# A change to a kernel

A Trainium2 kernel in Tile. Each change is traced through the code before it is run; then its result is given, and at the end why.

## The inputs

From the reference program:

~~~python
D_MODEL = 2048
BATCH = 1
SEQ = 256
DEPTH = 1
DEC_BATCH = 8
DEC_SEQ = 1
PAST_LEN = 2048
PAGE_SIZE = 128
D_MIX = D_MODEL
D_A = D_MIX // 2
D_B = D_MIX - D_A
H_A = 4
DK = D_A // H_A
DV = D_A // H_A
G_B = 8
CONV_W = 3
D_FF = 5504
CHUNK = 64
GATE_CAP = 15.0
EPS = 1e-6
D_IN_TOT = 4 * D_A + 2 * H_A + 3 * D_B
kernel_name = "hymba_mlstm_shortconv_macaron_step"
_drawn_inputs = setup_inputs
def setup_inputs(seed: int = 0) -> dict:
    key = jax.random.key(seed)
    ks = iter(jax.random.split(key, 32))
    f32 = jnp.float32
    def nrm(shape, scale):
        return jax.random.normal(next(ks), shape, f32) * scale
    def gain(shape):
        return 1.0 + nrm(shape, 0.05)
    b_in = jax.random.normal(next(ks), (DEPTH, H_A), f32) * 0.1
    b_fg = 3.0 + jax.random.normal(next(ks), (DEPTH, H_A), f32) * 0.1
    return {
        "x_prompt": nrm((BATCH, SEQ, D_MODEL), 1.0),
        "x_sample": nrm((DEC_BATCH, DEC_SEQ, D_MODEL), 1.0),
        "state_mlstm_C": nrm((DEPTH, DEC_BATCH, H_A, DK, DV), 0.1),
        "state_mlstm_n": nrm((DEPTH, DEC_BATCH, H_A, DK), 0.1),
        "state_mlstm_m": nrm((DEPTH, DEC_BATCH, H_A), 1.0),
        "state_conv": nrm((DEPTH, DEC_BATCH, CONV_W - 1, D_B), 1.0),
        "norm_ffn1": gain((DEPTH, D_MODEL)),
        "ffn1_gate": nrm((DEPTH, D_MODEL, D_FF), D_MODEL ** -0.5),
        "ffn1_up": nrm((DEPTH, D_MODEL, D_FF), D_MODEL ** -0.5),
        "ffn1_down": nrm((DEPTH, D_FF, D_MODEL), D_FF ** -0.5),
        "norm_mix": gain((DEPTH, D_MODEL)),
        "w_in": nrm((DEPTH, D_MODEL, D_IN_TOT), D_MODEL ** -0.5),
        "b_gates": jnp.concatenate([b_in, b_fg], axis=-1),
        "conv_w": nrm((DEPTH, CONV_W, D_B), CONV_W ** -0.5),
        "conv_b": nrm((DEPTH, D_B), 0.02),
        "norm_mlstm": gain((DEPTH, D_A)),
        "norm_conv": gain((DEPTH, D_B)),
        "w_out": nrm((DEPTH, D_MIX, D_MODEL), D_MIX ** -0.5),
        "norm_ffn2": gain((DEPTH, D_MODEL)),
        "ffn2_gate": nrm((DEPTH, D_MODEL, D_FF), D_MODEL ** -0.5),
        "ffn2_up": nrm((DEPTH, D_MODEL, D_FF), D_MODEL ** -0.5),
        "ffn2_down": nrm((DEPTH, D_FF, D_MODEL), D_FF ** -0.5),
        "norm_final": gain((D_MODEL,)),
    }
def setup_inputs(seed=0):
    import zlib
    import numpy as np
    out = dict(_drawn_inputs(seed))
    spreads = {}
    factors = {'conv_b': 4.82, 'norm_mlstm': 3.775, 'norm_ffn2': 3.65}
    for name, (base, spread) in spreads.items():
        noise = np.random.default_rng([zlib.crc32(name.encode()), seed]).standard_normal(out[name].shape)
        drawn = base * np.exp(spread * noise) if base else spread * noise
        out[name] = __import__('jax').numpy.asarray(drawn.astype(out[name].dtype))
    for name, factor in factors.items():
        out[name] = (out[name] * factor).astype(out[name].dtype)
    return out
~~~

## The kernel

This version passes the check below. Parts that the changes do not touch are left out, as marked.

~~~python
from contextlib import ExitStack
import concourse.bass as bass
import concourse.tile as tile
from concourse import mybir
from concourse.masks import make_identity
from concourse._compat import with_exitstack
F32 = mybir.dt.float32
F32R = mybir.dt.float32r
F16 = mybir.dt.float16
AF = mybir.ActivationFunctionType
ALU = mybir.AluOpType
D = 2048
KB = D // 128
SEQ = 256
NS = 8
T = SEQ + NS
DFF = 5504
NFB = DFF // 128
HALVES = (range(0, 22), range(22, NFB))
DA = 1024
NH = 4
HD = 256
EPS = 1e-6
CAP = 15.0
WK = 8
WARM = 29
SW, SX, S3 = 2.0**14, 2.0**8, 2.0**8
SA = {"1": 2.0**9, "2": 2.0**7}
SEEN = 16
SUMS = (2.0**20, 2.0**60)
SQUARES = (2.0, 2.0**29)
NSTAT = 320
SPANS = [slice(128, T), slice(0, 128)]
BRANCHING = [getattr(mybir.EngineType, e) for e in ("SP", "Activation", "PE", "DVE")]
# ... lines 35 to 41 stand in the diff
PAIR_RATIO, TOKEN_RATIO = 2.0**6, 2.0**16
V_N1, V_MIX, V_N2, V_FIN = 0, 16, 32, 48
V_ML, V_NC, V_CB, V_CW = 64, 72, 80, 88
NV = 112
Q, K, V, O, GB, GC, XC = (8 * i for i in range(7))
def head_blocks(hd):
    return [p + 2 * hd + i for p in (Q, K, V) for i in range(2)]
def conv_blocks(cb):
    return [GC + cb, XC + cb, GB + cb]
MIX_ORDER = "h0 c0 h1 c1 c2 h2 c3 c4 h3 c5 c6 c7 o0 o1 o2 o3 o4 o5 o6 o7".split()
def mix_blocks(item):
    n = int(item[1])
    return {"h": head_blocks, "c": conv_blocks, "o": lambda ob: [O + ob]}[item[0]](n)
def down_order(pairs, n):
    order = []
    for p in range(-(-n // 2)):
        if p in pairs:
            for c in range(2):
                order += [("seven", p, c), ("one", 2 * p + 2 + c), ("rest", 2 * p + c)]
        elif p - 1 not in pairs:
            order += [("one", db) for db in range(2 * p, min(2 * p + 2, n))]
    return order
def weight_plan(a, apart=None):
    plan = []
    def add(key, src, n, m=128):
        parts = -(-n // WK)
        cut = [n * i // parts for i in range(parts + 1)]
        for k0, k1 in zip(cut, cut[1:]):
            plan.append((key, src[:, k0:k1, :], k1 - k0, m, 1))
    def ffn(layer, first):
        gu, d = a[f"w{layer}gu"], a[f"w{layer}d"]
        for half, blocks in enumerate(HALVES):
            for j in blocks:
                if j >= first and (apart is None or j not in apart[layer]):
                    add((layer, "g", j), gu[j, 0], KB)
                    add((layer, "u", j), gu[j, 1], KB)
            pairs = SEVEN_DOWN[layer][half] if apart else ()
            b0, b1 = blocks[0], blocks[-1] + 1
            for kind, db, *_ in down_order(pairs, KB):
                if kind != "seven":
                    k0 = b0 + KB if kind == "rest" else b0
                    add((layer, "d", half, db), d[db][:, k0:b1, :], b1 - k0)
    four = a["w1gu"][0:2].rearrange("j g p k m -> p (j g) k m")
    for k0, nk, j0, nj in FIRST:
        plan.append(("four", four[:, j0 : j0 + nj, k0 : k0 + nk, :], nj * nk, 128, nj))
    ffn("1", 2)
    add("gates", a["wg"], KB, 64)
    for item in MIX_ORDER:
        for b in mix_blocks(item):
            add(("in", b), a["win"][b], KB)
    half = KB // 2
    for k0 in (0, half):
        for db in range(2):
            add(("out", db), a["wout"][db][:, k0 : k0 + half], half)
    for db in range(2, KB):
        add(("out", db), a["wout"][db], KB)
    ffn("2", 0)
    return plan
def hymba_step(tc: tile.TileContext, a: dict):
    nc = tc.nc
    with tc.tile_pool(name="shared", bufs=1) as pool:
        bad = pool.tile([1, 1], mybir.dt.int32, name="bad")
        ident = pool.tile([128, 128], F32, name="ident")
        beyond = pool.tile([128, SEQ], F32, name="beyond")
        shared = (ident, beyond)
        step(tc, a, shared, bad)
        again = nc.values_load(
            bad, engines=BRANCHING, min_val=0, max_val=1,
            skip_runtime_bounds_check_because="a comparison writes 0 or 1",
        )
        with tc.If(again == 0, preferred_fallthrough_block=False, label="held") as held:
            pass
        with held.Else():
            step(tc, a, shared)
@with_exitstack
def step(ctx: ExitStack, tc: tile.TileContext, a: dict, shared, bad=None):
    nc = tc.nc
    ident, beyond = shared
    PSUM = bass.MemoryType.PSUM
    half_size = bad is not None
    PART = F16 if half_size else F32R
# ... lines 123 to 129 stand in the diff
    hpool = ctx.enter_context(tc.tile_pool(name="hpool", bufs=1))
    xpool = ctx.enter_context(tc.tile_pool(name="xpool", bufs=1))
    wpool = ctx.enter_context(tc.tile_pool(name="wpool", bufs=3))
    tmp = ctx.enter_context(tc.tile_pool(name="tmp", bufs=2))
    psum = ctx.enter_context(tc.tile_pool(name="psum", bufs=4, space=PSUM))
    vecs = const.tile([128, NV], F32, name="vecs")
    h = []
    hpair = []
    for kb in range(0, KB, 2):
        t = hpool.tile([128, 2, T], F32, name=f"h{kb}", tag=f"h{kb}")
        hpair.append(t)
        h += [t[:, 0, :], t[:, 1, :]]
    bg = const.tile([64, 1], F32, name="bg")
    queue.dma_start(bg, a["bg"])
    ctx.enter_context(tc.manual_schedule())
    nc.scalar.dma_start(vecs, a["vecs"])
    nc.sync.dma_start(h[0], a["xt"][:, 0, :])
    if half_size:
        ones16 = const.tile([128, 128], F16, name="ones16")
        nc.vector.memset(ones16, 1.0)
    ones = const.tile([128, 128], F32, name="ones")
    nc.vector.memset(ones, 1.0)
    warm = const.tile([128, 1], F32, name="warm")
    nc.vector.memset(warm, 0.0)
    nc.scalar.copy(warm, warm)
    if half_size:
        for _ in range(WARM):
            idle = psum.tile([128, 512], F32, tag="ps", name="idle", bufs=8)
            nc.tensor.matmul(idle[:, :128], ones16, ones16, start=True, stop=True)
    zeros = const.tile([128, SEQ], F32, name="zeros")
    nc.vector.memset(zeros, 0.0)
    rs, eps = {}, {}
    for n, g in ((D, 1.0 / (sw * sx)), (D, 1.0), (HD, 1.0), (128, 1.0)):
        rs[n, g] = s = (g / (2.0 * n)) ** (1.0 / 3.0)
        eps[n, g] = const.tile([128, 1], F32, name=f"eps{n}_{g}")
        nc.vector.memset(eps[n, g], EPS / (s * s))
    gains = vecs
    if half_size:
        gains = const.tile([128, V_FIN], F32, name="gains")
    if half_size:
        make_identity(nc, ident)
        nc.gpsimd.memset(beyond, 1.0)
        nc.gpsimd.affine_select(
            beyond, beyond, pattern=[[1, SEQ]], compare_op=ALU.is_gt, fill=0.0, base=0,
            channel_multiplier=-1,
        )
    plan = weight_plan(a, SEVEN if half_size else None)
    ready = []
    def high(dst, src, scale=1.0):
# ... lines 179 to 182 left out
    def low(dst, src, hi, scale=1.0):
        hi = hi if half_size else hi.bitcast(F32)
        if half_size or not isinstance(scale, float):
            nc.vector.scalar_tensor_tensor(
                dst, src, scale, hi, op0=ALU.mult, op1=ALU.subtract
            )
        else:
            nc.vector.tensor_tensor(dst, src, hi, op=ALU.subtract)
    def fetch():
# ... lines 192 to 203 left out
        for src, (h_, l_), cols in pairs:
# ... lines 205 to 207 left out
            lows.append((l_, src, h_, sw))
        release()
        held.append((lows, (key, hi, lo, n)))
# ... lines 211 to 213 left out
    def release():
        for lows, tile_ in held:
            for x in lows:
                low(*x)
            ready.append(tile_)
        held.clear()
    seq, agenda = [0], {}
    def at(delta, fn, *args):
        agenda.setdefault(int(seq[0]) + delta, []).append((fn, args))
# ... lines 223 to 256 left out
    def prepare(pool, layer):
        gu, d = a[f"w{layer}gu"], a[f"w{layer}d"]
        jobs = []
        for half, blocks_ in enumerate(HALVES):
            jobs += [(j, gu[j, 0], gu[j, 1]) for j in SEVEN[layer] if j in blocks_]
            cut = slice(blocks_[0], blocks_[0] + KB)
            for p in SEVEN_DOWN[layer][half]:
                jobs.append((("d", half, p), d[2 * p][:, cut], d[2 * p + 1][:, cut]))
# ... lines 265 to 270 left out
        def load(j, c):
            raws[c] = raw = pool.tile([128, 4, 4, 128], F32, tag="raw", name="sraw", bufs=2)
            for g in range(2):
                blocks = sources[j][g].rearrange("p (s k) m -> p s k m", s=2)
                queue.dma_start(raw[:, 2 * g : 2 * g + 2], blocks[:, :, ks[c], :])
        def blocks(j, c):
# ... lines 277 to 285 left out
        def all_sums(j, c):
# ... lines 287 to 292 left out
            nc.vector.tensor_tensor(raw[:, 3], raw[:, 2], raw[:, 3], op=ALU.add)
            nc.vector.tensor_tensor(raw[:, 1], raw[:, 3], raw[:, 1], op=ALU.subtract)
            nc.vector.tensor_tensor(
                raw[:, 0:4:2], raw[:, 0:4:2],
                raw[:, 1].unsqueeze(1).to_broadcast([128, 2, 4, 128]), op=ALU.subtract,
# ... lines 298 to 302 left out
        for n, (j, *_) in enumerate(jobs):
            for s, fn, c in (
                (2, blocks, 0), (3, blocks_low, 0), (3, blocks, 1), (4, blocks_low, 1),
                (5, all_sums, 0), (6, sums_low, 0), (7, all_sums, 1), (8, sums_low, 1),
            ):
                steps.setdefault(8 * n + s - (3 if n == 0 else 0), []).append((fn, j, c))
            for c in range(2):
                s = -4 if n == 0 else 8 * n + (-2, 0)[c]
                steps.setdefault(s, []).append((load, j, c))
# ... lines 312 to 316 left out
    def chunk_by_seven(j, c, x, forms, banks):
# ... lines 318 to 321 left out
        left, right = slice(0, TH), slice(TH, T)
        def form(n):
            return lambda k: forms[k][:, :, n]
        work = (
            (0, p, 1, lambda k: x[k][:, :, left]), (1, p, 0, lambda k: x[k + 8][:, :, left]),
            (2, r, 0, form(3)),
        )
        if c == 1:
            work = (
                (0, q, 0, lambda k: x[k][:, :, right]), (2, q, 2, form(1)), (3, q, 1, form(0)),
                (1, p, 2, form(2)),
            )
        for n, (f, ps, col, b) in enumerate(work):
            out = ps[:, col * TH : (col + 1) * TH]
            for k in range(8):
                for term, (w, part) in enumerate(((hi, 0), (hi, 1), (lo, 0))):
# ... lines 338 to 343 left out
    def product_beside(key, x):
        tick()
        ps = bank()[:, :T]
        for k0 in range(0, KB, WK):
# ... lines 348 to 351 left out
            for k in range(0, n, 4):
                for term, (w, part) in enumerate(((hi, 0), (hi, 1), (lo, 0))):
                    for c in range(4):
                        nc.tensor.matmul(
                            ps[32 * c : 32 * c + 32], w[:, k + c, :32],
                            x[k0 + k + c][:, part, :], start=(k0 + k + term == 0),
                            stop=(k0 + k + 4 == KB and term == 2), tile_position=(0, 32 * c),
                        )
            if k0 + n < KB:
                fetch()
        return ps
    def products2(keys, x, order):
        ps = [bank()[:, :T] for _ in keys]
        k = 0
        while k < len(order):
            tick()
            for j, key in enumerate(keys):
# ... lines 369 to 382 left out
    def products_by_span(keys, x, order, spans):
# ... lines 384 to 388 left out
        for _ in range(len(ready) + len(plan)):
# ... lines 390 to 392 left out
            held[tile_[0]].append(tile_)
            fetch()
        for cols in spans:
            for key in keys:
# ... lines 397 to 399 left out
                for n_, (_, hi, lo, n) in enumerate(held[key]):
# ... lines 401 to 409 left out
    def products4(x, ahead):
# ... lines 411 to 413 left out
        for g, (k0, nk, j0, nj) in enumerate(FIRST):
# ... lines 415 to 421 left out
            for n, (w, part) in enumerate(((hi, 0), (hi, 1), (lo, 0))):
                for k in range(nk):
                    for j in range(nj):
                        nc.tensor.matmul(
                            ps[j0 + j], w[:, nk * j + k, :], x[k0 + k][:, part, :],
                            start=(k0 + k + n == 0), stop=(k0 + k == KB - 1 and n == 2),
                        )
        return ps
    def t264(tag, bufs=2, p=128):
        return tmp.tile([p, T], F32, tag=tag, name=tag, bufs=bufs)
    def split(dst, src, scale):
        high(dst[:, 0, :], src, scale)
        low(dst[:, 1, :], src, dst[:, 0, :], scale)
    stat = squares = None
    stats, norms, verdicts = [], [], []
    if half_size:
        stat = const.tile([128, NSTAT], F32, name="stat")
        nc.gpsimd.memset(stat, 2.0 * SUMS[0])
        squares = const.tile([128, 6], F32, name="squares")
        twins = const.tile([128, 2, PAIRS], F32, name="twins")
        twin = iter(range(PAIRS))
    def watch(ps, rows=None):
        if half_size:
            j, n = len(stats), ps.shape[-1]
            stats.append(j)
            for r in rows or [slice(0, 128)]:
                nc.vector.tensor_reduce(
                    stat[r, j : j + 1], ps[r, n - SEEN : n], axis=mybir.AxisListType.X,
                    op=ALU.add, apply_absolute_value=True,
                )
    def watch_norm(ssum):
        if half_size:
            j = 2 * len(norms)
            norms.append(j)
            for i, op in enumerate((ALU.min, ALU.add)):
                nc.vector.tensor_reduce(
                    squares[:, j + i : j + i + 1], ssum, axis=mybir.AxisListType.X, op=op
                )
    def judge_pairs(pairs):
        one, other = pairs[:, 0], pairs[:, 1]
        n = one.shape[-1]
        ok = tmp.tile([128, 3, n], F32, tag="okp", name="okp", bufs=1)
        nc.vector.scalar_tensor_tensor(
            ok[:, 0], one, PAIR_RATIO, other, op0=ALU.mult, op1=ALU.is_ge
        )
        nc.vector.scalar_tensor_tensor(
            ok[:, 1], other, PAIR_RATIO, one, op0=ALU.mult, op1=ALU.is_ge
        )
        nc.vector.memset(ok[:, 2], 1.0)
        nc.vector.scalar_tensor_tensor(
            ok[:, 2, :3], squares[:, 0::2], TOKEN_RATIO, squares[:, 1::2], op0=ALU.mult,
            op1=ALU.is_ge,
        )
        all_ok = const.tile([128, 1], F32, name=f"verdict{len(verdicts)}")
        nc.vector.tensor_reduce(all_ok, ok, axis=mybir.AxisListType.XY, op=ALU.min)
# ... lines 477 to 483 stand in the diff
        )
        all_ok = const.tile([128, 1], F32, name=f"verdict{len(verdicts)}")
        nc.vector.tensor_reduce(all_ok, ok, axis=mybir.AxisListType.X, op=ALU.min)
        verdicts.append(all_ok)
    def rsqrt(out, ssum, n, g=1.0, later=False):
        s = rs[n, g]
        w = ssum.shape[-1]
        narrow = w <= NS
        def part(tag):
            if narrow:
                return tmp.tile([128, NS], F32, tag=tag + "8", name=tag + "8", bufs=2)
            return t264(tag, 1)
        y = part("rs_y")
        nc.scalar.activation(
            y[:, :w], ssum, AF.Abs_reciprocal_sqrt, bias=eps[n, g], scale=1.0 / (n * s * s)
        )
        def newton():
            q = part("rs_q")
            nc.vector.scalar_tensor_tensor(
                q[:, :w], y[:, :w], -1.0, y[:, :w], op0=ALU.mult, op1=ALU.mult
            )
            nc.vector.scalar_tensor_tensor(
                q[:, :w], ssum, n * EPS, q[:, :w], op0=ALU.add, op1=ALU.mult
            )
            nc.vector.scalar_tensor_tensor(
                out, q[:, :w], 3.0 * n * s * s, y[:, :w], op0=ALU.add, op1=ALU.mult
            )
        if later:
            return newton
        newton()
    def column_sums(*src):
        ps = bank()[:, : src[0].shape[-1]]
        for i, s in enumerate(src):
            nc.tensor.matmul(ps, ones, s, start=(i == 0), stop=(i == len(src) - 1))
        return ps
    def form_blocks():
        return tmp.tile([128, 7, TH], F32, tag="y7", name="form_b", bufs=1)
    def form_sums(b):
        t = tmp.tile([128, 4, TH], F32, tag="form_t", name="form_t", bufs=FORM_BUFS)
        side.tensor_tensor(t[:, 0:2], b[:, 1:4:2], b[:, 0:2], op=ALU.subtract)
        side.tensor_tensor(t[:, 2], b[:, 3], t[:, 0], op=ALU.subtract)
        side.tensor_tensor(t[:, 3], t[:, 2], b[:, 2], op=ALU.subtract)
        return t
    def form_parts(pool, tag, t):
        x = pool.tile([128, 2, 4, TH], PART, tag=tag, name=tag)
        high(x[:, 0], t)
        at(0.5 if seq[0] == int(seq[0]) else 1, low, x[:, 1], t, x[:, 0])
        return x
    class Norm:
        def __init__(self, tag, col):
            self.tag, self.col, self.x, self.acc = tag, col, [None] * KB, None
            self.forms = []
# ... lines 536 to 538 left out
        def cut(self, kb):
# ... lines 540 to 548 left out
            else:
                high(x[:, 0, :], h[kb], gain)
                later = self.col != V_N1 and kb < KB - 1
# ... lines 552 to 556 left out
        def form(self, k):
            b = form_blocks()
            for i, kb in enumerate((k + 8, k)):
# ... lines 560 to 563 left out
            self.parts = form_sums(b)
        def form_split(self, k):
            self.forms.append(form_parts(self.fpool, f"f{k}", self.parts))
        def square(self, kb):
            new = self.acc is None
            sq = t264("acc", 1) if new else t264("sq")
            side.tensor_tensor(sq, h[kb], h[kb], op=ALU.mult)
            if new:
                self.acc = sq
            else:
                side.tensor_tensor(self.acc, self.acc, sq, op=ALU.add)
        def square_pairs(self, pool, pairs):
            for i in pairs:
# ... lines 577 to 580 left out
                else:
                    nc.vector.tensor_tensor(self.acc, self.acc, sq, op=ALU.add)
                if i == KB // 2 - 1:
                    acc = t264("acc", 1)
                    nc.vector.tensor_tensor(acc, self.acc[:, 0], self.acc[:, 1], op=ALU.add)
                    self.acc = acc
        def finish_span(self, cols, *rest):
            self.ssum = column_sums(self.acc[:, cols], *rest)
            newton = rsqrt(self.r[:, cols], self.ssum, D, later=True)
            if half_size:
                j = len(stats)
                stats.append(j)
                nc.scalar.activation(
                    t264("ta")[:, : cols.stop - cols.start], self.ssum, AF.Copy, scale=2.0**10,
# ... lines 595 to 597 left out
        def finish(self, *rest):
            self.r = t264("rstd", 1)
# ... lines 600 to 602 left out
    def ffn(layer, norm, done, start=None, end=None):
        with ExitStack() as stack:
            apool = stack.enter_context(tc.tile_pool(name=f"act_{norm.tag}", bufs=1))
            norm.fpool = fpool = stack.enter_context(
                tc.tile_pool(name=f"forms_{norm.tag}", bufs=1)
            )
            early = {}
            sevens = SEVEN[layer] if half_size else []
            def gate_up(j, which):
                return early.pop((j, which), None) or product((layer, which, j), norm.x, range(KB))
            first = True
            seven = {}
            def activated(j, i, zu, sg):
                nc.vector.tensor_tensor(zu, zu, sg, op=ALU.mult)
                act[j] = t = apool.tile([128, 2, T], PART, tag=f"a{i}", name=f"a{i}")
                high(t[:, 0, :], zu, sa[layer])
                rest = t[:, 1, :], zu, t[:, 0, :], sa[layer]
                if lag[0] and j < blocks[-1] - 2:
                    at(1.5, low, *rest)
                else:
                    low(*rest)
            def assemble(banks):
                p, q, r = (b[:, : 3 * TH].rearrange("p (n t) -> p n t", n=3) for b in banks)
                m1 = tmp.tile([128, TH], F32, tag="m1", name="m1", bufs=1)
                nc.scalar.copy(m1, p[:, 0])
                y = tmp.tile([128, 7, TH], F32, tag="y7", name="y7", bufs=1)
                def twice(v):
                    return v.unsqueeze(1).to_broadcast([128, 2, TH])
                def halves():
                    nc.vector.tensor_tensor(y[:, 0:5:4], p[:, 1:3], twice(m1), op=ALU.add)
                    nc.vector.tensor_tensor(y[:, 5:7], q[:, 1:3], twice(y[:, 4]), op=ALU.add)
                    nc.vector.tensor_tensor(y[:, 1:4:2], q[:, 0:2], y[:, 5:7], op=ALU.add)
                    nc.vector.tensor_tensor(y[:, 2], y[:, 6], r[:, 0], op=ALU.subtract)
                    nc.vector.tensor_reduce(
                        twins[:, :, next(twin)], y[:, 1:4:2, TH - SEEN :],
                        axis=mybir.AxisListType.X, op=ALU.add, apply_absolute_value=True,
                    )
                return y, halves
            def by_seven(j, i):
                y, halves = assemble(seven.pop(j))
                z = y[:, 0:4].rearrange("p (g s) t -> p g (s t)", g=2)
                sg = t264("tb")
                def scaled():
                    nc.vector.tensor_tensor(
                        z, z, norm.r.unsqueeze(1).to_broadcast([128, 2, T]), op=ALU.mult
                    )
                    nc.scalar.activation(sg, z[:, 0], AF.Silu)
                at(1, halves)
                at(1, scaled)
                at(2, activated, j, i, z[:, 1], sg)
            if half_size:
# ... lines 654 to 672 stand in the diff
                act = {}
                forms = []
                downs = SEVEN_DOWN[layer][half] if half_size else ()
                order = []
                for i, j in enumerate(blocks):
                    if j in sevens:
                        order += [("seven", i, j, 0)]
                    elif j - 2 in sevens:
                        order += [("seven", i - 2, j - 2, 1), ("one", i, j, 0)]
                    else:
                        order += [("one", i, j, 0)]
                for kind, i, j, c in order:
                    if kind == "seven":
                        if c == 0:
                            seven[j] = [bank() for _ in range(3)]
                        chunk_by_seven(j, c, norm.x, norm.forms, seven[j])
                        if c == 1:
                            by_seven(j, i)
                        continue
                    if first and start is not None:
                        ps4 = start()
                        for n, ps in enumerate(ps4):
                            early[n // 2, "gu"[n % 2]] = ps
                        for step, pairs in ((0, (0, 1)), (1, (2, 3)), (1.5, (4, 5)), (2, (6, 7))):
                            at(step, norm.square_pairs, fpool, pairs)
                        tick(0)
                        for which in "gu":
                            early[2, which] = product((layer, which, 2), norm.x, range(KB))
                    if half_size and j == (3 if start is not None else 1):
                        room = 2 * (sevens[0] - j) - 2
                        for k in range(9):
                            when = 1 + int(k * room / 8 * 2) / 2
                            if k:
                                at(when, norm.form_split, k - 1)
                            if k < 8:
                                at(when, norm.form, k)
                        for fn, *what in steps.pop(-4):
                            at(2, fn, *what)
                    if half_size and j == sevens[0] - 3:
                        step_no[0] = -4
                    lag[0] = half_size and j >= (3 if start is not None else 1)
# ... lines 714 to 723 stand in the diff
                        first = False
                    zg = t264("ta")
                    nc.vector.tensor_tensor(zg, pg, norm.r, op=ALU.mult)
                    watch(pg)
                    sg = t264("tb")
                    nc.scalar.activation(sg, zg, AF.Silu)
                    pu = gate_up(j, "u")
                    zu = t264("tc")
                    nc.vector.tensor_tensor(zu, pu, norm.r, op=ALU.mult)
                    activated(j, i, zu, sg)
                    watch(pu)
                apart = 2 if half == 1 and end is not None else 0
                lag[0] = bool(downs)
                scale = 0.5 / (sw * sa[layer])
                x = [act[j] for j in blocks]
                def down_by_seven(p):
                    y, halves = assemble(seven.pop(p))
                    def summed():
                        both = hpair[p].rearrange("p i t -> p (i t)")
                        nc.vector.scalar_tensor_tensor(
                            both, y[:, 0:4].rearrange("p s t -> p (s t)"), scale, both,
                            op0=ALU.mult, op1=ALU.add,
                        )
                    at(1, halves)
                    at(1, summed)
                for kind, db, *c in down_order(downs, KB - apart):
                    if kind == "seven":
                        if c[0] == 0:
                            seven[db] = [bank() for _ in range(3)]
                        chunk_by_seven(("d", half, db), c[0], x, forms, seven[db])
# ... lines 754 to 760 stand in the diff
                    nc.vector.scalar_tensor_tensor(
                        h[db], ps, scale, h[db], op0=ALU.mult, op1=ALU.add
                    )
                    if half == 1:
                        if kind == "one":
                            done(db)
                        elif db % 2:
                            done(db - 1)
                            done(db)
                    watch(ps)
                lag[0] = False
                release()
                if apart:
                    keys = [(layer, "d", half, db) for db in range(KB - apart, KB)]
                    end(keys, act, list(blocks), scale)
    n1 = Norm("1", V_N1)
    def ahead(part):
        k0, n, j0, _ = part
        if j0 == 0:
            if k0:
                nc.sync.dma_start(
                    hpair[k0 // 2][:, k0 % 2 : k0 % 2 + n, :], a["xt"][:, k0 : k0 + n, :]
                )
            for kb in range(k0, k0 + n):
                n1.cut(kb)
    nm = Norm("m", V_MIX)
    ffn("1", n1, nm.block, lambda: products4(n1.x, ahead))
    n2 = Norm("2", V_N2)
    step_no[0] = None
    mix(tc, a, nm, n2, h, dict(
        const=const, tmp=tmp, psum=psum, ident=ident, ones=ones, zeros=zeros, vecs=vecs, bg=bg,
        product=product, product_beside=product_beside, products2=products2, split=split, rsqrt=rsqrt, column_sums=column_sums, t264=t264,
        bank=bank, at=at, tick=tick, queue=queue, side=side,
        beyond=beyond, half_size=half_size,
        watch=watch, high=high, low=low, PART=PART, s3=s3,
        out_scale=1.0 / (sw * s3),
    ))
    nf = Norm("f", V_FIN)
    spans = SPANS if half_size else [slice(0, T)]
    nf.r = t264("rstd", 1)
    def gained(kb, cols):
        gain = vecs[:, V_FIN + kb : V_FIN + kb + 1]
        nc.scalar.activation(h[kb][:, cols], h[kb][:, cols], AF.Copy, scale=gain)
    def done(kb):
        nf.square(kb)
        gained(kb, slice(0, T))
    def scaled(i, cols, dma):
        t = hpair[i][:, :, cols]
        r = nf.r[:, cols].unsqueeze(1).to_broadcast([128, 2, cols.stop - cols.start])
        nc.vector.tensor_tensor(t, t, r, op=ALU.mult)
        dma.dma_start(a["yt"][:, 2 * i : 2 * i + 2, cols], t)
    NP = KB // 2
    def end(keys, act, order, scale):
        sums, late = [], []
        def early_span(cols, sums):
            nf.finish_span(cols, *sums)()
            gained(KB - 1, cols)
            for i in range(NP - 2):
                scaled(i, cols, nc.sync)
            late.append(cols)
        for key, cols, ps in products_by_span(keys, act, order, spans):
            db = key[-1]
            t = h[db][:, cols]
            nc.vector.scalar_tensor_tensor(t, ps, scale, t, op0=ALU.mult, op1=ALU.add)
            sq = t264("sq")[:, : cols.stop - cols.start]
            nc.vector.tensor_tensor(sq, t, t, op=ALU.mult)
            sums.append(sq)
            if cols is spans[0]:
                watch(ps)
            if db < KB - 1:
                gained(db, cols)
            elif cols is not spans[-1]:
                at(1.5, early_span, cols, sums)
                sums = []
        newton = nf.finish_span(cols, *sums)
        gained(KB - 1, cols)
        for c in late:
            for i in (NP - 2, NP - 1):
                scaled(i, c, nc.sync)
        newton()
    early = []
    def judge_early():
        early.append(len(stats))
        judge(stat[:, : early[0]], SUMS)
        judge(squares, SQUARES)
        judge(twins.rearrange("p g n -> p (g n)"), SUMS)
        judge_pairs(twins)
# ... lines 848 to 854 stand in the diff
            ok[:, 1], late, SUMS[1], ok[:, 0], op0=ALU.is_le, op1=ALU.mult, accum_out=count
        )
        ps = bank()[:1, :1]
        for i, v in enumerate(verdicts):
            nc.tensor.matmul(ps, v, ones[:, :1], start=(i == 0), stop=False)
        nc.tensor.matmul(ps, count, ones[:, :1], start=False, stop=True)
# ... lines 861 to 867 stand in the diff
    scaled(0, cols, queues[0])
    if half_size:
        counted, least = judge_late()
        scaled(1, cols, queues[1])
        nc.vector.tensor_scalar(bad, counted, least, None, op0=ALU.is_lt)
        tc.no_sync_barrier()
        tc.mark_branch_hint_location("held", "LikelyTaken", engines=BRANCHING)
        tc.no_sync_barrier()
    for i in range(1 + half_size, NP):
        scaled(i, cols, queues[i])
def mix(tc, a, nm, n2, h, e):
    nc = tc.nc
    const, tmp, psum, vecs, zeros, ones = (
        e["const"], e["tmp"], e["psum"], e["vecs"], e["zeros"], e["ones"])
    ident, bg = e["ident"], e["bg"]
    product, split, rsqrt, column_sums, t264 = (
        e["product"], e["split"], e["rsqrt"], e["column_sums"], e["t264"])
    bank, at, tick, queue, side = e["bank"], e["at"], e["tick"], e["queue"], e["side"]
    watch, high, low, PART = e["watch"], e["high"], e["low"], e["PART"]
    all_k = range(KB)
    def project(b, out=None, tag="ta"):
        ps = product(("in", b), nm.x, all_k)
        z = out if out is not None else t264(tag)
        nc.vector.tensor_tensor(z, ps, nm.r, op=ALU.mult)
        watch(ps)
        return z
    outer = ExitStack()
    keep = outer.enter_context(tc.tile_pool(name="keep", bufs=1))
    x3 = [None] * 16
    for cb in range(8):
        x3[8 + cb] = keep.tile([128, 2, T], PART, tag=f"yb{cb}", name=f"yb{cb}")
    ha = [keep.tile([128, 2, T], F32, tag=f"ha{i}", name=f"ha{i}") for i in range(NH)]
    inner = ExitStack()
    mp = inner.enter_context(tc.tile_pool(name="mixp", bufs=1))
    def gates_scaled():
        nc.vector.tensor_tensor(zg, psg, nm.r[:64], op=ALU.mult)
        watch(psg, [slice(0, 4), slice(32, 36)])
    zg = t264("ta", p=64)
    if e["half_size"]:
        rows64 = mp.tile([128, 64], F32, name="rows64")
        nc.vector.memset(rows64, 0.0)
        for g in range(2):
            nc.vector.tensor_reduce(
                rows64[:, 32 * g : 32 * g + 16],
                ident.rearrange("p (c g r) -> p g r c", c=4, g=2)[:, g],
                axis=mybir.AxisListType.X, op=ALU.add,
            )
        beside = e["product_beside"]("gates", nm.x)
        parts = t264("tb")
# ... lines 917 to 932 left out
    la, lb, lc = t264("sq", p=64), t264("tc", p=64), own("yc", 64)
# ... lines 934 to 949 left out
    side.memset(ua[:, :, 0:2], 0.0)
    at(2, lambda: side.tensor_copy(uas[:, :, :, 0:2], buf))
# ... lines 952 to 962 left out
    def gates_series():
        for n in (13, 11, 9, 7, 5, 3):
            nc.vector.scalar_tensor_tensor(
                lc[f], lc[f], 1.0 / n, lb[f], op0=ALU.add, op1=ALU.mult
            )
    def gates_rows():
        nc.vector.scalar_tensor_tensor(lc[f], lc[f], 1.0, la[f], op0=ALU.add, op1=ALU.mult)
        nc.vector.tensor_scalar_min(lb[f], gl[f], 0.0)
        nc.vector.scalar_tensor_tensor(gl[f], lc[f], -2.0, lb[f], op0=ALU.mult, op1=ALU.add)
        nc.vector.tensor_copy(rows[:, 0, :], gl[32:36, :SEQ])
        nc.vector.tensor_tensor_scan(
            rows[:, 1, :], rows[:, 0, :], gl[0:4, :SEQ], 0.0, op0=ALU.add, op1=ALU.max
# ... lines 975 to 977 left out
    def gates_by_token():
# ... lines 979 to 997 left out
        nc.vector.tensor_tensor(mi, gs[:, 32:36], m0, op=ALU.add)
        nc.vector.tensor_tensor(ms, mi, gs[:, 0:4], op=ALU.max)
        nc.vector.tensor_tensor(si, mi, ms, op=ALU.subtract)
        nc.vector.tensor_tensor(wi, gs[:, 0:4], ms, op=ALU.subtract)
# ... lines 1002 to 1010 left out
    class Head:
        def __init__(self, hd):
# ... lines 1013 to 1024 left out
            for n, b in enumerate(head_blocks(hd)):
                t = mp.tile([128, T], F32, tag=f"qkv{n}", name="qkv", bufs=2)
                qkv.append(project(b, out=t))
# ... lines 1028 to 1058 left out
        def mask_log_f(self):
            self.ex = []
            for sb in range(2):
# ... lines 1062 to 1072 left out
                self.ex.append(x)
        def decays(self):
            for sb, x in enumerate(self.ex):
                w = SEQ - 128 * sb
                nc.vector.tensor_tensor_scan(
                    x, x, zeros[:, :w], icol[:, sb, self.hd : self.hd + 1],
                    op0=ALU.add, op1=ALU.add,
                )
                nc.vector.tensor_tensor(x, x, self.bc[:, 1, 128 * sb :], op=ALU.subtract)
# ... lines 1082 to 1105 left out
        def weigh(self):
            self.p = []
            for sb in range(2):
# ... lines 1109 to 1114 left out
                self.p.append(t)
# ... lines 1116 to 1123 left out
        def keys_values(self):
            pk, pv = self.pk, self.pv
            self.vt = vt = mp.tile([128, 2, HD + 1], F32, tag="vt", name="vt")
            side.memset(vt[:, :, HD : HD + 1], 1.0)
# ... lines 1128 to 1135 left out
        def outputs(self):
            self.po = [bank()[:, : HD + 1] for _ in range(2)]
            for tb, po in enumerate(self.po):
                for sb in range(tb + 1):
                    c = 128 * (tb - sb)
                    nc.tensor.matmul(
                        po, self.p[sb][:, c : c + 128], self.vt[:, sb, :],
                        start=(sb == 0), stop=(sb == tb),
                    )
        def size(self):
            self.den = mp.tile([128, 2], F32, tag="den", name="den", bufs=2)
            for tb, po in enumerate(self.po):
                nc.scalar.activation(self.den[:, tb : tb + 1], po[:, HD : HD + 1], AF.Abs)
# ... lines 1149 to 1151 left out
        def spread(self):
            self.ss = ss = mp.tile([128, 2], F32, tag="ss", name="ss", bufs=2)
            for tb, po in enumerate(self.po):
                junk = mp.tile([128, HD], F32, tag="jkh", name="jkh")
                nc.scalar.activation(
                    junk, po[:, :HD], AF.Square, scale=self.den[:, tb : tb + 1],
                    accum_out=ss[:, tb : tb + 1],
# ... lines 1159 to 1162 left out
        def normed(self):
# ... lines 1164 to 1166 left out
            for tb, po in enumerate(self.po):
                nc.scalar.activation(
                    ht[:, tb, :], po[:, :HD], AF.Copy, scale=self.rt[:, tb : tb + 1]
                )
        def by_channel(self):
            self.pt = pt = bank()
            for eb in range(2):
                for tb in range(2):
                    nc.tensor.transpose(
                        pt[:, 256 * eb + 128 * tb : 256 * eb + 128 * tb + 128],
                        self.ht[:, tb, 128 * eb : 128 * eb + 128], ident,
# ... lines 1178 to 1182 left out
        def state(self):
            self.pc = []
            for db in range(2):
                pc = bank()
                self.pc.append(pc)
                for sb in range(2):
                    nc.tensor.matmul(
                        pc[:, : HD + 1], self.kt[:, sb, 128 * db : 128 * db + 128],
                        self.vt[:, sb, :], start=(sb == 0), stop=(sb == 1),
                    )
        def keep_state(self):
            co = mp.tile([128, 2, HD + 1], F32, tag="co", name="co")
            for db, pc in enumerate(self.pc):
                nc.scalar.copy(co[:, db, :], pc[:, : HD + 1])
# ... lines 1197 to 1206 left out
        def sample_vectors(self):
# ... lines 1208 to 1215 left out
            nc.vector.scalar_tensor_tensor(
                nn, nn, si[:, hd : hd + 1], r[:, HD : 2 * HD], op0=ALU.mult, op1=ALU.add
# ... lines 1218 to 1231 left out
        def sample_state(self, n):
# ... lines 1233 to 1236 left out
            self.c.append(c)
        def sample_rows(self, n):
            rb = mp.tile([128, 2, 2 * HD], F32, tag="rb", name="rb", bufs=3)
            queue.dma_start(rb, self.dr[2 * n : 2 * n + 2].partition_broadcast(128))
            self.rb.append(rb)
# ... lines 1242 to 1247 left out
        def sample_update(self, n):
            rb, c = self.rb[n], self.c[n]
            for b in range(2):
                col = SEQ + 2 * n + b
                for eb in range(2):
                    nc.vector.scalar_tensor_tensor(
                        c[:, b, eb], rb[:, b, HD : 2 * HD], self.v[eb][:, col : col + 1],
                        c[:, b, eb], op0=ALU.mult, op1=ALU.add,
# ... lines 1256 to 1286 left out
    class Conv:
        def __init__(self, cb):
            self.cb = cb
            self.zc = project(GC + cb, tag="ta")
            self.zx = project(XC + cb, tag="tb")
# ... lines 1292 to 1317 left out
        def other_taps(self):
            for dst, tap in self.taps:
                for j in (1, 2):
                    nc.vector.scalar_tensor_tensor(
                        dst, tap(j), self.col(j), dst, op0=ALU.mult, op1=ALU.add
# ... lines 1323 to 1326 left out
        def square(self):
            self.sq = t264("sq")
# ... lines 1329 to 1380 left out
    with tc.tile_pool(name="x3a", bufs=1, reuse_waits="tile") as x3p:
        for i, ob in enumerate(ob for ob in range(8) if ob not in last):
# ... lines 1383 to 1386 left out
        def result(db, ps):
            nc.vector.scalar_tensor_tensor(
                h[db], ps, e["out_scale"], h[db], op0=ALU.mult, op1=ALU.add
            )
            n2.block(db)
            watch(ps)
        order = list(range(8, 16)) + list(range(8))
        for db, ps in enumerate(e["products2"]([("out", 0), ("out", 1)], x3, order)):
            result(db, ps)
        for db in range(2, KB):
            result(db, product(("out", db), x3, order))
# ... lines 1398 to 1406 left out
def kernel(**inputs):
# ... lines 1408 to 1413 left out
    arrays["xt"] = _f(x.T.reshape(KB, 128, T).transpose(1, 0, 2))
# ... lines 1415 to 1425 left out
    wo = i["w_out"][0].reshape(KB, 128, D)[order].reshape(D, D)
# ... lines 1427 to 1439 left out
    outs = {
        "yt": (128, KB, T), "c_p": (128, NH, 2, HD + 1), "m_p": (NH, 1), "conv_p": (128, 8, 2),
# ... lines 1442 to 1470 left out
~~~

## The check

Each version is built for the chip and then run in the instruction-level simulator with its race detector on. The run must end, and the outputs must be finite and agree with the reference within bounds. A version can fail by a data race, a semaphore race, a deadlock, NaN or inf, wrong values, a read of memory that it has not written, or a refusal by the build. The simulator fills memory that was never written with NaN and refuses most reads of bytes that still belong to an earlier tile. Tile gives a tile its slot at its first write; tiles of one tag take their slots in the order in which the code first writes them, while other ready work may be reordered; a deadlock over slots is found when the kernel is built. The race detector takes semaphore waits and drains, with what follows from them, as order. Queue order serves between TensorE's matmuls and transposes, except in the row-tile case below; on another engine it does not order a compute instruction's write after an earlier compute instruction's read, whatever the distance. It also counts as data races, when nothing orders them, two engines on one PSUM bank and 32-partition quadrant, reads included; two matmuls from different row tiles of one tiling mode into one bank and quadrant; and two Pool instructions in which different Q7 cores both read or both write the same 16 partitions, the cores being counted from each operand's start partition. A wait on an engine's compute instruction covers its earlier compute instructions. Most reads of SBUF or PSUM bytes last written under another tensor's name are refused, padding included.

## Change 1, to the kernel above

~~~diff
--- before.py
+++ after.py
@@ -35,7 +35,7 @@
 FIRST = [(k, 1, 0, 4) for k in range(4)]
 FIRST += [(k, 2, j, 2) for k in range(4, KB, 2) for j in (0, 2)]
 SEVEN = {n: list(range(j, 22, 3)) + list(range(22, NFB, 3)) for n, j in (("1", 10), ("2", 7))}
-SEVEN_DOWN = {"1": ((2, 4, 6), (2, 4)), "2": ((2, 4, 6), (2, 4))}
+SEVEN_DOWN = {"1": ((3, 5), (3, 5)), "2": ((3, 5), (3, 5))}
 PAIRS = sum(len(v) for v in SEVEN.values())
 PAIRS += sum(len(v) for halves in SEVEN_DOWN.values() for v in halves)
 TH = T // 2
@@ -123,7 +123,7 @@
     sw, sx, s3 = (SW, SX, S3) if half_size else (1.0, 1.0, 1.0)
     sa = SA if half_size else {"1": 1.0, "2": 1.0}
     AHEAD = 5 if half_size else 2
-    FORM_BUFS = 1
+    FORM_BUFS = 2
     queue = nc.gpsimd if half_size else nc.sync
     side = nc.gpsimd if half_size else nc.vector
     const = ctx.enter_context(tc.tile_pool(name="const", bufs=1))
@@ -477,7 +477,8 @@
         verdicts.append(all_ok)
     def judge(x, bounds):
         n = x.shape[-1]
-        ok = tmp.tile([128, NSTAT], F32, tag="ok", name="ok", bufs=1)[:, :n]
+        ok = tmp.tile([128, 7, TH], F32, tag="y7", name="ok", bufs=1)
+        ok = ok.rearrange("p n t -> p (n t)")[:, :n]
         nc.vector.tensor_scalar(ok, x, bounds[0], None, op0=ALU.is_ge)
         nc.vector.scalar_tensor_tensor(
             ok, x, bounds[1], ok, op0=ALU.is_le, op1=ALU.mult
@@ -654,19 +655,14 @@
                 spool = stack.enter_context(tc.tile_pool(name=f"seven_{norm.tag}", bufs=1))
                 prepare(spool, layer)
             def form(k):
-                b = [t264(tag) for tag in ("ta", "tb")]
-                for y, j in zip(b, (k + 8, k)):
-                    y_ = act[blocks[j]]
-                    side.tensor_tensor(y, y_[:, 0, :], y_[:, 1, :], op=ALU.add)
-                b = [y.rearrange("p (s t) -> p s t", s=2) for y in b]
-                tag, n = (("form_t", 4), ("y7", 7))[k % 2]
-                t = tmp.tile([128, n, TH], F32, tag=tag, name="form_t", bufs=1)[:, :4]
-                (b11, b12), (b21, b22) = ((y[:, 0], y[:, 1]) for y in b)
-                side.tensor_tensor(t[:, 0], b12, b11, op=ALU.subtract)
-                side.tensor_tensor(t[:, 1], b22, b12, op=ALU.subtract)
-                side.tensor_tensor(t[:, 2], b22, t[:, 0], op=ALU.subtract)
-                side.tensor_tensor(t[:, 3], t[:, 2], b21, op=ALU.subtract)
-                forms.append(t)
+                b = form_blocks()
+                for n, i in enumerate((k + 8, k)):
+                    y = act[blocks[i]]
+                    side.tensor_tensor(
+                        b[:, 2 * n : 2 * n + 2].rearrange("p s t -> p (s t)"), y[:, 0, :],
+                        y[:, 1, :], op=ALU.add,
+                    )
+                forms.append(form_sums(b))
             def form_split(k):
                 forms[k] = form_parts(apool, f"fa{k}", forms[k])
             for half, blocks in enumerate(HALVES):
@@ -714,10 +710,11 @@
                     if downs and j == blocks[-1]:
                         paused, step_end[0] = step_end[0], min(step_end[0], step_no[0] + 1)
                         for k in range(9):
+                            when = 2 + int(1.5 * k) / 2
                             if k:
-                                at(2 + k / 2, form_split, k - 1)
+                                at(when, form_split, k - 1)
                             if k < 8:
-                                at(2 + k / 2, form, k)
+                                at(when, form, k)
                     pg = gate_up(j, "g")
                     if first:
                         norm.finish()
@@ -754,7 +751,7 @@
                         if c[0] == 1:
                             down_by_seven(db)
                         continue
-                    if downs and db == 2:
+                    if downs and db == 3:
                         step_end[0] = paused
                     over = range(KB if kind == "rest" else 0, len(x))
                     ps = product((layer, "d", half, db), x, over)
@@ -848,7 +845,7 @@
     def judge_late():
         late = stat[:, early[0] : len(stats)]
         n = len(stats) - early[0]
-        ok = tmp.tile([128, 2, n], F32, tag="ok", name="ok", bufs=1)
+        ok = tmp.tile([128, 7, TH], F32, tag="y7", name="ok", bufs=1)[:, 0:2, :n]
         nc.vector.tensor_scalar(ok[:, 0], late, SUMS[0], None, op0=ALU.is_ge)
         count = const.tile([128, 1], F32, name="count")
         nc.vector.scalar_tensor_tensor(
@@ -861,7 +858,7 @@
         return ps, 128.0 * (len(verdicts) + n) - 0.5
     if half_size:
         more = 2 * sum(len(p) for p in SEVEN_DOWN["2"])
-        at(2 * NFB + 2 * KB + more - 3, judge_early)
+        at(2 * NFB + 2 * KB + more - 2, judge_early)
     ffn("2", n2, done, end=end)
     queues = [nc.sync, nc.scalar] * 3 + [nc.sync] * 2
     cols = spans[-1]
~~~

### Trace

1. Hunks in order.
- `SEVEN_DOWN`: pairs (2,4,6)/(2,4) become (3,5)/(3,5) in both layers. Touches `down_order`, `weight_plan`, the `prepare` jobs, `PAIRS`, and the shape of `twins`.
- `FORM_BUFS` 1 to 2: tag `form_t` in `tmp`.
- `judge`: `ok` moves from tag `ok` to tag `y7` ([128,7,132], bufs 1), viewed flat.
- `form(k)` of the down stage: uses `form_blocks` (`y7`) and `form_sums` (`form_t`); `ta`/`tb` are no longer used there.
- Form schedule: `when = 2 + int(1.5 * k) / 2`.
- Resume of `step_end`: at `db == 3`, no longer 2.
- `judge_late`: `ok` moves to `y7`, sliced `[:, 0:2, :n]`.
- `judge_early`: offset -3 becomes -2.

2. `down_order((3,5), 16)`: p=0..2 give ones 0..5. p=3 gives seven, one 8, rest 6, seven, one 9, rest 7. p=4 is skipped. p=5 gives seven, one 12, rest 10, seven, one 13, rest 11. p=6 is skipped, and p=7 gives 14, 15. Each db occurs once. With n=14 (layer 2, half 1) the list ends at rest 11, and 14, 15 go to `end`. `weight_plan` walks the full 16 with the same pairs, so the `end` keys come last in both. The keys match.

3. `PAIRS`. `SEVEN["1"]` has 4+7=11 and `SEVEN["2"]` has 5+7=12. The down pairs were 10 and are now 8, so `PAIRS` goes from 33 to 31. `next(twin)` runs 23+8=31 times, so every `twins` column is written and the iterator does not run out. Each one/rest still calls `watch`, so the count of `stats` is unchanged.

4. Does a finished block get used before its seven product arrives? For p=5 in half 1: rest 10 adds to `h[10]`, then c=1 runs, then `summed` at +1 (the tick of one 13), then rest 11. `done(10)` and `done(11)` follow rest 11. `summed` precedes both. In layer 1 the last `done` is 15, as `kb < KB - 1` expects. Closed.

5. Algebra of the forms. `b[:,0:2]` holds halves b11, b12 of block k+8, and `b[:,2:4]` holds b21, b22 of block k. `form_sums` gives b12-b11, b22-b12, b22-t0, t2-b21, identical to the removed lines. Both operands of the add are [128,264]. Pool touches SBUF only, and every operand starts at partition 0, so each core keeps its own partitions.

6. Form timing. Let S be the seq value after c=1 of the last gate/up pair (40, 19). The values of `when` are 2, 2.5, 3.5, 4, 5, 5.5, 6.5, 7, 8. Ticks: g +1, u +2, down 0..5 at +3..+8, first chunk of pair 3 at +9. The last `form_split` is at +8 and its `low` at +8.5, before +9. Formerly the last split was at +6, with the chunk at +7. The margin is the same. Whether a chunk ticks is in lines left out; `more` counts two ticks per pair, which fits.

7. `y7`, one slot. Does `form(0)` at S+2 overtake the last `by_seven` tile? `at(2, activated, ...)` was appended at S before `form(0)` in the same key's list. In `activated`, 40 < 42-2 is false (19 < 21-2 also), so `low(*rest)` runs at once. The last read of that `y` comes before the first write of `b`. Each `b` is used up inside its own `form`. `form(7)` is at +7, and the next `assemble` tile is written only after +9. Closed.

8. `form_t`, two slots. The `low` reader of tile k is at `when` of k+1 plus 0.5. For k=0 that is 3.0, before tile 2 at 3.5. For k=1 it is 4.0, and tile 3 is also written at 4.0. `form(3)` was appended to that key earlier, so its first write precedes `low` of tile 1 in the code. Is that a cycle? Tile 3's writer is Pool (`side`); tile 1's reader is on VectorE and needs only the `high` result, t and the destination. Nothing in `low` needs `form(3)`. VectorE therefore releases the slot while Pool waits. The unchanged `Norm` schedule under one slot had the stronger form: `form(k)` follows `form_split(k-1)` directly, with `low` half a tick later. No cycle is found here.

9. The forms read `act[blocks[k+8]]` up to index 15. In half 1 that is j=37, whose c=1 lies six ticks before S; `activated` at +2 and its `low` at +3.5 are both before S. In half 0 it is j=15, also long done.

10. `judge_early`. Ticks in layer 2 before `end`: 31 single blocks × 2 + 12 pairs × 2 = 86; down 30 + 8 = 38; total 124. The key is 86+32+8-2 = 124, the tick of rest 11. The last seven c=1 is at tick 122, and its `halves` and `summed` at 123. All `twins` columns are written before the judge reads them. At -3 the key would have been 123, with `judge_early` appended earlier than `halves`; the new offset avoids that. `watch` of rest 11 comes after and falls to `judge_late`, which starts at `early[0]`. No statistic is lost.

11. `judge` in `y7`: the tile has 924 columns, and n is at most 320, then 6, then 62. The previous `y` has its last read in `summed` at 123. Every judge instruction is VectorE, and each judge tile is finished before the next. `judge_late` needs a handful of columns, under 132; `ok[:, 0]` is written before it is read, and `ok[:, 1]` is only written. No unwritten column is read.

12. Space: `form_t` adds 2112 bytes, the tag `ok` removes 1280, and `twins` shrinks by 16. Growth is under 1 KiB per partition. The total cannot be formed from the printed lines.

13. Preparation steps. The pause begins at the last block and ends at down 3 (tick +6), with the first chunk at +9; formerly resume was at +5 and the chunk at +7. Three ticks now stand where two did, so the weights are ready no later relative to need. Could they run ahead and wait on a slot that a later chunk frees? Half 0 now has also two plain products (14, 15) between pair 5 and block 22, so the gap between c=0 chunks is 8 ticks instead of 6. The lines that advance `step_no` and set `step_end`, and the bufs of the prepared tiles, are left out. Within `steps`, the raw loads and readers keep their relative order at any pace. No printed line shows a fault.

14. `end`: `early_span` scales pairs 0..5. Blocks 10 and 11 are complete, and gained in `done`, before `end` starts. PSUM banks of pair 5 are read by `halves` at 123, before the span products.

15. Weighing. Order, counts, algebra, the `y7` sequence and the judge key all close. The riskiest new access is Pool's first write of `y7` in `form(0)` at S+2, closed by `at(2, activated, ...)` being appended first and by the immediate `low(*rest)`. What remains is the unseen pace of the preparation steps and the unseen space total; a slot deadlock would be the likeliest failure. The forecast is a pass.

Verdict before the run: it passes the check (chance of passing: 77 in 100).

### Result

The version passed the check. It also gave the right result on a Trainium2 chip.

## Why change 1 passed

A near version read memory that it had not written, or went out of bounds:

~~~text
RuntimeError: Attempt to read data for sbuf tensor twins_179 (id: 30) accessed memory that's partially uninitialized
~~~

From that version to this one:

~~~diff
--- before.py
+++ after.py
@@ -859,5 +859,5 @@
     if half_size:
         more = 2 * sum(len(p) for p in SEVEN_DOWN["2"])
-        at(2 * NFB + 2 * KB + more - 3, judge_early)
+        at(2 * NFB + 2 * KB + more - 2, judge_early)
     ffn("2", n2, done, end=end)
     queues = [nc.sync, nc.scalar] * 3 + [nc.sync] * 2
~~~

The tightest spot is the last column of `twins`. `next(twin)` is taken 23 + 8 = 31 times, and the final one belongs to pair 5 of layer 2, half 1. Counting one tick per product or chunk, the gate/up stage takes 31 × 2 + 12 × 2 = 86 and the down stage 16 + 4 and 14 + 4, which makes 124 before `end`. The tail of `down_order` is now chunk c=1 (122), one 13 (123), rest 11 (124), so `at(1, halves)` lands on 123.

`judge_early` is put into the agenda before `ffn("2", ...)` starts. With `- 3` its key is 86 + 32 + 8 - 3 = 123, ahead of `halves` in the same list, and `judge` reads all of `twins` while its last column is unwritten. That is the near version's message, a read of `twins` that is "partially uninitialized". With `- 2` the key is 124, one tick after the write.

Under the old pairs (2, 4) that chunk also fell on 122 and `halves` on 123, but products 12 and 13 followed and the key was 86 + 32 + 10 - 3 = 125. Those trailing products were the protection. `at` appends each entry to the list of its key. That `tick` runs such a list in the order appended, and that each chunk ticks once, is inferred, since those bodies are left out; the message agrees with both.

The trace in hindsight. The forecast was right. Step 10 decided it: key 124, last `halves` at 123, and `judge_early` ahead of `halves` had the offset stayed `- 3`. Steps 6, 10 and 13 rested on left-out tick and preparation lines; step 12 left the space total open. The pass settles the space doubt, the slot-deadlock doubt of steps 8 and 13, and the pace of the prepared weights. The near version's message supports the assumed one tick per chunk.

To carry over. When a change reorders work whose deferred steps are placed by tick counts, recount the tick of the last deferred write and of any reader with a hard-coded key; at an equal key, the entry appended first runs first.
